# A change to a kernel

A Trainium2 kernel in raw Bass. Each change is traced through the code before it is run; then its result is given, and at the end why.

## The inputs

From the reference program:

~~~python
D_MODEL = 1024
BATCH = 1
SEQ = 256
DEPTH = 2
HEAD_DIM = 64
ATTN_SCALE = HEAD_DIM ** -0.5
ROPE_THETA = 10000.0
Q_BLOCK = 128
NEG_INF = -1e30
NORM_EPS = 1e-6
A_HEADS = D_MODEL // (4 * HEAD_DIM)
A_KV_HEADS = max(1, A_HEADS // 2)
A_WINDOW = 128
B_HEADS = D_MODEL // (4 * HEAD_DIM)
B_KV_HEADS = 1
CMP_STRIDE = 16
CMP_LEN = 2 * CMP_STRIDE
CMP_HIDDEN = 4 * HEAD_DIM
SLC_LEN = 64
SLC_TOPK = 16
NSA_WINDOW = 512
SLC_FORCED_SCORE = 1e9
C_HEAD_DIM = 128
C_HEADS = D_MODEL // (2 * C_HEAD_DIM)
CONV_WIDTH = 4
GDN_CHUNK = 64
D_FF_RAW = -(-8 * D_MODEL // 3)
D_FF = -(-D_FF_RAW // 256) * 256
A_Q = A_HEADS * HEAD_DIM
A_KV = A_KV_HEADS * HEAD_DIM
B_Q = B_HEADS * HEAD_DIM
B_KV = B_KV_HEADS * HEAD_DIM
B_GATES = 3 * B_HEADS
C_QK = C_HEADS * C_HEAD_DIM
MIX_WIDTH = A_Q + B_Q + C_QK
IN_SPLITS = (A_Q, A_KV, A_KV, B_Q, B_KV, B_KV, B_KV, B_KV, B_KV, B_KV, B_GATES, 3 * C_QK, C_QK, C_HEADS, C_HEADS)
IN_WIDTH = sum(IN_SPLITS)
N_HEADS = 16
A_HEADS_2 = 8
def setup_inputs(seed=0):
    out = dict(first_inputs(seed))
    for name, value in second_inputs(seed + 1).items():
        if name != "x":
            out[name + "_2"] = value
    return out
def setup_inputs(seed=0):
    import zlib
    import numpy as np
    out = dict(_drawn_inputs(seed))
    spreads = {}
    factors = {'attn_sinks': 5.828,
     'cmp_pe_k': 8.0,
     'cmp_pe_v': 3.861,
     'idx_k_norm_2': 3.211,
     'ffn_norm_2': 2.752,
     'conv_b_2': 2.769,
     'final_norm_2': 2.835}
    for name, (base, spread) in spreads.items():
        noise = np.random.default_rng([zlib.crc32(name.encode()), seed]).standard_normal(out[name].shape)
        drawn = base * np.exp(spread * noise) if base else spread * noise
        out[name] = jnp.asarray(drawn.astype(out[name].dtype))
    for name, factor in factors.items():
        out[name] = (out[name] * factor).astype(out[name].dtype)
    return out
~~~

## The kernel

This version passes the check below. Parts that the changes do not touch are left out, as marked.

~~~python
import concourse.bass as bass
from concourse import mybir
from contextlib import ExitStack
F32 = mybir.dt.float32
F32R = mybir.dt.float32r
ALU = mybir.AluOpType
ACT = mybir.ActivationFunctionType
AX = mybir.AxisListType
P = 128
S = 256
QT = S // P
D = 1024
KT = D // P
HD = 64
NG = 4
# ... lines 16 to 18 left out
CH = 512
HALF = KT * CH // 2
AHEAD = 3
ADA_L = 6 * D // CH
ADA = L1 * ADA_L
ADA_FIRST = 2 * D // CH
SLOTS = 3
# ... lines 26 to 63 left out
def hybrid_then_mixture(nc, xT, c, vec1, vec2, consts, dist, table, ada, w_mix, w_tok, w_cmp, w_out, w_gu, w_dn,
# ... lines 65 to 70 left out
    ada_at = []
# ... lines 72 to 89 left out
    def ada_chunks(n):
        for _ in range(n):
            if late_ada(len(ada_at)):
                ada_at.extend([None] * (2 + ADA_FIRST))
            ada_at.append(count["chunk"])
            chunk_end.append(("sums", len(ada_at)))
            count["chunk"] += 1
    def late_ada(m):
        return ADA_L - 2 <= m < ADA_L + ADA_FIRST or m >= ADA - 2
    NEXT_ADA = (1, 3, 5, 7)
    IN_ADA = (2, 4)
    UP, DOWN, OUT = ["columns"] * 11, ["down"] * 8, ["columns"] * 2
    ada_chunks(ADA_FIRST)
    for l in range(L1):
# ... lines 104 to 108 left out
        phase(f"gu{l}", UP)
# ... lines 110 to 119 left out
    ada_at.extend([None] * 2)
    ada_alone = [m for m in range(ADA) if ada_at[m] is None]
    late = [u for l in range(L1) for u in range(phases[f"out{l}"]["u0"], phases[f"out{l}"]["u0"] + AHEAD)]
    norm_input = [None, "out0", "dn0", "out1", "dn1", None, "o0", "down0", "o1", "down1"]
    in_place = 4
    split_norms = [n for n in range(len(norm_input) - 1) if n != in_place]
    norm_end = [KT * (n + 1 - (n >= in_place)) for n in range(len(norm_input))]
    ctx = ExitStack()
    with ctx:
# ... lines 129 to 133 left out
        ring = sb("ring", [P, SLOTS, KT * CH])
# ... lines 135 to 138 left out
        sizes = dict(ring=4 * SLOTS * KT * CH, h=4 * KT * S, mix=4 * KT * S, lg=4 * DEPTH * NG * S)
# ... lines 140 to 144 left out
        c_silu = sb("c_silu", [P, KT])
# ... lines 146 to 152 left out
        pT = sb("pT", [P, 2, QT, NG * P])
# ... lines 154 to 167 left out
        w_lo = split_part("w_lo", "ring", 0, SLOTS, KT * CH)
# ... lines 169 to 174 left out
        def view(at, *shape):
            size = 1
            for n in shape:
                size *= n
            flat = arena[:, at:at + size]
            if len(shape) == 1:
                return flat
            if len(shape) == 2:
                return flat.rearrange("p (a b) -> p a b", a=shape[0])
            return flat.rearrange("p (a b c) -> p a b c", a=shape[0], b=shape[1])
# ... lines 185 to 204 left out
        XT = view(16384, NCH, P)
        T1 = view(17408, NCH, P)
        U = view(3072, NCH, GD)
        wT = view(512, GH, P)
        st = view(12800, GH, GD)
        z = view(19456, QT, GH * GD)
        tokp = view(20480, QT, TOKW)
        gB = view(13312, NCH, P)
        sq_tok = view(17408, NCH, GD)
        o_n = view(15360, NCH, GD)
        raw = view(21056, 8, S)
        dist_sb = view(21056, 2, BIAS_W)[0:33]
        tab_rows = view(21824, 2, BIAS_W)[0:16]
        rot = view(14336, 7, S)
# ... lines 219 to 226 stand in the diff
        wi = view(6400, QT, 16)
        max8 = view(6432, 8)
        rel = mix[:, :, :].rearrange("p (a s) n -> p a s n", a=2)
        score, work, selm = h[:, 0:2, :], h[:, 2:4, :], h[:, 4:6, :]
        bank = ctx.enter_context(nc.psum_tensor("bank", [P, 8, 512], F32))
        def vec(l, name):
            at, n = V1[name]
            return v1[:, l, at:at + n]
        def vec_b(l, name):
            at, n = V2[name]
            return v2[:, l, at:at + n]
        def const(name):
            at, n = CN[name]
            return cn[:, at:at + n]
# ... lines 241 to 244 left out
        def along(ap, n):
            return ap.rearrange("p (m a) -> p m a", a=1).to_broadcast([ap.shape[0], ap.shape[1], n])
# ... lines 247 to 251 left out
        slot_in = [sem(f"slot_in{s}") for s in range(SLOTS)]
        gemm_ready = sem("gemm_ready")
        gemm_freed = sem("gemm_freed")
        c_ready = sem("c_ready")
        x_ready = sem("x_ready")
        acc_ready = sem("acc_ready")
        mod_ready = sem("mod_ready")
        late_in = sem("late_in")
        mod_read = sem("mod_read")
        sq_ready = sem("sq_ready")
        ssq_ready = sem("ssq_ready")
        std_ready = sem("std_ready")
# ... lines 264 to 340 left out
        def hybrid_units(l):
# ... lines 342 to 352 left out
            for qt in range(QT):
# ... lines 354 to 362 left out
                us.append(dict(
                    q=[rot[r, 3 + t, qs] for t, r in heads],
                    k=[rot[r, 5 if r is LO else 6, 0:w] for _, r in heads], w=w,
                    bias=causal, sink=None, gate=gates[1],
                    pv=[(0, 4, lambda kt: tokp[:, kt, 2 * HD:3 * HD])], start=False, end=False, qs=qs, evac=evac))
                us.append(dict(
                    q=[rot[r, 3 + t, qs] for t, r in heads],
                    k=[rot[r, 6 if r is LO else 5, 0:w] for _, r in heads], w=w,
# ... lines 371 to 402 left out
        def _(sp):
            sp.dma_start(c_in[:, :], c).then_inc(c_loaded, 16)
            def load(n, src, size):
                if n >= SLOTS:
                    kind, value = chunk_end[n - SLOTS]
                    sp.wait_ge(gemm_ready if kind == "event" else acc_ready, value)
                sp.dma_start(ring[:, n % SLOTS, 0:size], src).then_inc(slot_in[n % SLOTS], 16)
            def load_phase(name, src, per_chunk, size):
                ph = phases[name]
                n0, e0, chunks = ph["n0"], ph["e0"], ph["chunks"]
                turns = (chunks - SLOTS) // SLOTS if per_chunk else 0
                for j in range(min(SLOTS, chunks)):
                    load(n0 + j, src[j], size)
                if turns > 1:
                    with sp.Fori(0, turns) as i:
                        for j in range(SLOTS):
                            sp.wait_ge(gemm_ready, i * (SLOTS * per_chunk) + e0 + per_chunk * (j + 1))
                            sp.dma_start(ring[:, (n0 + j) % SLOTS, 0:size].rearrange("p (a n) -> p a n", a=1),
                                         src[bass.ds(i * SLOTS + SLOTS + j, 1)].rearrange("a p n -> p a n"))\
                                .then_inc(slot_in[(n0 + j) % SLOTS], 16)
                    done = SLOTS * (turns + 1)
# ... lines 424 to 427 left out
            full = KT * CH
            def load_ada(m):
                load(ada_at[m], ada[m], full)
            for l in range(L1):
                if l == 0:
# ... lines 433 to 439 left out
                    for m in range(2, ADA_FIRST):
                        load_ada(m)
                m = ADA_L * l + ADA_FIRST
                for j, at in enumerate(phases[f"in{l}"]["at"]):
# ... lines 444 to 448 left out
                    if j in IN_ADA:
                        load_ada(m + IN_ADA.index(j))
# ... lines 451 to 460 left out
                load_phase(f"gu{l}", w_gu[l], 4, full)
# ... lines 462 to 480 left out
            sp.wait_ge(h_ready, norm_end[-1])
# ... lines 482 to 484 left out
        def _(pe):
            def chunk_in(n):
                pe.wait_ge(slot_in[n % SLOTS], 16 * (n // SLOTS + 1))
# ... lines 488 to 530 left out
            def columns_chunk(name, nn, j, src, first=None, after=None):
                for part in range(2):
                    u = phases[name]["u0"] + 2 * nn + part
                    half_in(u)
                    w = split_half(u, CH // 2)
                    if first is not None and j + part == 0:
# ... lines 537 to 545 left out
            def tokens_chunk(name, nn, j):
                for part in range(2):
                    u = phases[name]["u0"] + 2 * nn + part
                    half_in(u)
                    w = split_half(u, CH // 2)
                    for qt in range(QT):
                        if part == 0:
                            tile_free(name, j + qt)
                        last = token_tile(bank[:, (j + qt) % 4, CH // 2 * part:CH // 2 * (part + 1)], w, 0, CH // 2,
                                          (hi_T, h_lo), qt)
                        if part == 1 or qt == QT - 1:
                            last.then_inc(gemm_ready, 1)
            def norm_sums(n):
                for k in range(KT):
                    if k % 2 == 0:
                        pe.wait_ge(sq_ready, 4 * n + k // 2 + 1)
                    last = nc.tensor.matmul(bank[:, 7, 0:S], const("ones"), h[:, k, :],
                                            start=(k == 0), stop=(k == KT - 1))
                last.then_inc(ssq_ready, 1)
            def modulations(m0, m1):
                for m in range(m0, m1):
# ... lines 567 to 573 stand in the diff
            def attention(name, m_next=None):
                u0, u1 = stages[name]
                def scores(u):
                    U = units[u]
                    if u >= 2:
                        pe.wait_ge(logits_done, u - 1)
                    for s in range(NG):
                        last = nc.tensor.matmul(bank[:, 2 * (u % 2) + s // 2, (s % 2) * S:(s % 2) * S + U["w"]],
                                                U["q"][s], U["k"][s], start=True, stop=True)
                    last.then_inc(scores_ready, 1)
                def transposes(u):
                    pe.wait_ge(probs_ready, u + 1)
                    if u >= 1:
                        pe.wait_ge(pt_ready, u)
                    for kt, n in key_tiles(u):
# ... lines 589 to 592 left out
                def values(u):
# ... lines 594 to 598 left out
                    for lo, hi, v in U["pv"]:
                        for kt, n in tiles:
                            last = nc.tensor.matmul(
                                bank[0:HD, 6, lo * P:hi * P], v(kt), pT[0:n, u % 2, kt, lo * P:hi * P],
# ... lines 603 to 606 left out
                for u in range(u0, u1):
                    if m_next and u == u0 + 2:
                        modulations(m_next, m_next + 1)
# ... lines 610 to 632 left out
            def delta_net(l, m_next):
# ... lines 634 to 649 left out
                for lv in range(LEVELS):
                    if lv == 3:
                        modulations(m_next, m_next + 1)
                    pe.wait_ge(mb_ready, l * LEVELS + lv + 1)
                    for half in range(2):
                        if lv:
                            pe.wait_ge(x_upd, l * 2 * LEVELS + 2 * (lv - 1) + half + 1)
                        for i in range(4):
                            ch = 4 * half + i
                            last = nc.tensor.matmul(bank[:, half, i * P:i * P + P], MbT[:, lv % 2, ch, :],
                                                    X[:, ch, :] if lv else ident, start=True, stop=True)
                        last.then_inc(t1_ready, 1)
                    for half in range(2 if lv else 0):
                        pe.wait_ge(t1_copied, l * 2 * (LEVELS - 1) + 2 * (lv - 1) + half + 1)
                        for i in range(4):
                            ch = 4 * half + i
                            if lv < LEVELS - 1:
                                nc.tensor.matmul(bank[:, 2 + half, i * P:i * P + P], XT[:, ch, :], T1[:, ch, :],
                                                 start=True, stop=True)
                            last = nc.tensor.matmul(bank[:, 4 + half, i * P:i * P + P], T1[:, ch, :], XT[:, ch, :],
# ... lines 670 to 696 left out
                modulations(m_next + 1, m_next + 2)
# ... lines 698 to 701 left out
                pe.wait_ge(mix_ready, done)
                for nn in range(2):
                    columns_chunk(name, nn, 4 * nn, (hi_T, mix_lo))
            def up(name, first, m_next=None):
                ph = phases[name]
                u0, t0 = ph["u0"], ph["t0"]
                def one(j, split, free):
                    for part in range(2):
                        pe.wait_ge(w_lo_ready, split + part)
                        w = split_half(u0 + 2 * j + part, CH // 2)
                        if j + part == 0:
                            pe.wait_ge(gemm_freed, free + 1)
                            first_tiles(w, (hi_T, h_lo), first)
                            continue
                        for m in range(2):
                            pe.wait_ge(gemm_freed, free + 2 * part + m)
                            channel_tile(bank[:, 2 * part + m, 0:S], w, m * P, (hi_T, h_lo)).then_inc(gemm_ready, 1)
                turns = 11 // SLOTS
                pe.wait_ge(gemm_freed, t0)
                with pe.Fori(0, turns) as i:
# ... lines 722 to 729 stand in the diff
                for j in range(KT):
                    if name == "dn0" and j in NEXT_ADA:
                        m = ADA_L + NEXT_ADA.index(j)
                        if m == ADA_L:
                            pe.wait_ge(mod_read, 2)
                        modulations(m, m + 1)
                    tile_free(name, j)
                    for part in range(2):
                        if j == 0:
                            pe.wait_ge(hidden_ready, done - (5 if part == 0 else 0))
                        u = ph["u0"] + 2 * j + part
                        half_in(u)
                        wh, wl = split_half(u, P)
                        for k in range(FT // 2):
# ... lines 744 to 753 left out
            pe.wait_ge(std_ready, 1)
            modulations(0, ADA_FIRST)
            n = 0
            for l in range(L1):
# ... lines 758 to 762 left out
                m = ADA_L * l + ADA_FIRST
# ... lines 764 to 771 left out
                for nn in range(5):
                    if l == 0 and nn == 2:
                        pe.wait_ge(consts_in, 16 * 2)
                    columns_chunk(f"in{l}", nn, 4 * nn, (hi_T, h_lo), norm_end[n] - KT, rotate)
                modulations(m, m + 1)
# ... lines 777 to 787 left out
                modulations(m + 1, m + 2)
# ... lines 789 to 791 left out
                for kv in range(2):
                    nn = phases[f"cmp{l}"]["n0"] + kv
                    chunk_in(nn)
                    w = ring[:, nn % SLOTS, :].rearrange("p (k n) -> p k n", k=CMP_PAIRS)
# ... lines 796 to 803 left out
                        log_decays(l)
                pe.wait_ge(hid_ready, l + 1)
                w2k = vec(l, "w2k").rearrange("p (a n) -> p a n", a=2)
                w2v = vec(l, "w2v").rearrange("p (a n) -> p a n", a=2)
                for ht in range(2):
                    nc.tensor.matmul(bank[:, 6, 0:N_CMP], w2k[:, ht, :], hid[:, 0, ht, :], start=(ht == 0), stop=(ht == 1))
                for ht in range(2):
                    last = nc.tensor.matmul(bank[0:N_CMP, 6, 64:64 + HD], hid[:, 1, ht, :], w2v[:, ht, :],
                                            start=(ht == 0), stop=(ht == 1))
                last.then_inc(kc_ps_ready, 1)
                modulations(m + 2, m + 3)
                pe.wait_ge(kc_ready, l + 1)
                pe.wait_ge(gt_copied, 13 * l + 6)
                pe.wait_ge(g_arg, 4 * l + 4)
                attention(f"hybrid{l}", m + 3)
# ... lines 819 to 825 stand in the diff
            n += 1
            for l, name in enumerate(("even", "odd")):
                norm_sums(n)
                j = 0
                for nn, kind in enumerate(phases[name]["kinds"]):
                    if kind == "tokens":
                        tokens_chunk(name, nn, j)
                        j += 2
                    else:
                        columns_chunk(name, nn, j, (hi_T, h_lo), norm_end[n] - KT)
                        j += 4
                if l == 0:
                    tile_free("tail", 0)
                    for part in range(2):
                        u = phases["tail"]["u0"] + part
# ... lines 841 to 871 left out
                up(f"up{l}", norm_end[n + 1] - KT)
# ... lines 873 to 876 left out
        def _(act):
            ch = Chain(act, act_chain)
            def norm_squares(n):
# ... lines 880 to 892 left out
                nc.scalar.activation(std[:, :], bank[:, 7, 0:S], ACT.Sqrt, bias=const("eps"), scale=1.0 / D)\
                    .then_inc(std_ready, 1)
                if ph:
                    high(ahead[-1])
            def norm_high(n, shift=None):
                for k in range(KT):
                    act.wait_ge(hn_ready, KT * split_norms.index(n) + k + 1)
                    if shift is None:
# ... lines 901 to 904 left out
            def high(u, turn=None, late_now=False):
# ... lines 906 to 909 left out
                if part == 0:
                    act.wait_ge(slot_in[slot], arrived if turn is None else turn * 16 + arrived)
                if u >= AHEAD:
                    used = halves[u - AHEAD][3]
                    act.wait_ge(gemm_ready, used if turn is None else turn * (4 * SLOTS) + used)
                nc.scalar.activation(w_hi[:, u % AHEAD, 0:size], ring[:, slot, part * size:(part + 1) * size], ACT.Copy)\
# ... lines 916 to 922 left out
            def attention(name):
                u0, u1 = stages[name]
                def exps(u):
# ... lines 926 to 930 left out
                    if U["sink"] is not None:
                        last = nc.scalar.activation(esink[:, b, :], esink[:, b, :], ACT.Exp)
                    last.then_inc(exps_done, 1)
                def copy_pt(u):
# ... lines 935 to 937 left out
                    for kt, m in key_tiles(u):
                        last = nc.scalar.activation(pT[0:m, u % 2, kt, :], bank[0:m, 4 + kt, :], ACT.Copy)
# ... lines 940 to 969 left out
            def delta_net(l):
# ... lines 971 to 981 left out
                for lv in range(1, LEVELS):
                    for half in range(2):
                        act.wait_ge(t1_ready, l * 2 * LEVELS + 2 * lv + half + 1)
                        nc.scalar.activation(T1[:, 4 * half:4 * half + 4, :],
                                             bank[:, half, :].rearrange("p (a n) -> p a n", a=4), ACT.Copy)\
# ... lines 987 to 989 left out
                for half in range(2):
                    nc.scalar.activation(U[:, 4 * half:4 * half + 4, :],
                                         bank[:, half, :].rearrange("p (a n) -> p a n", a=4), ACT.Copy)
# ... lines 993 to 1019 left out
            nc.scalar.activation(c_silu[:, :], c_in[:, :], ACT.Silu).then_inc(c_ready, 1)
# ... lines 1021 to 1028 left out
            for l in range(L1):
# ... lines 1030 to 1073 left out
                ph = phases[f"gu{l}"]
                def gate_chunk(j, turn=None):
                    step = 0 if turn is None else turn * (4 * SLOTS)
                    chunk = j if turn is None else turn * SLOTS + j
# ... lines 1078 to 1084 left out
                turns = 11 // SLOTS
                with act.Fori(0, turns) as i:
                    for j in range(SLOTS):
                        gate_chunk(j, i)
                for j in range(SLOTS * turns, 11):
# ... lines 1090 to 1094 left out
            for l, name in enumerate(("even", "odd")):
# ... lines 1096 to 1100 left out
                for nn, kind in enumerate(phases[name]["kinds"]):
                    if kind == "tokens":
                        half = 0 if nn in (2, 4) else 1
                        high(u0 + 2 * nn + AHEAD)
                        for qt in range(QT):
                            take(name, j, vv2[:, qt, CH * half:CH * half + CH], bank[:, j % 4, :])
# ... lines 1107 to 1142 left out
                ph = phases[f"up{l}"]
                cw = vec_b(l, "conv_w").rearrange("p (j t) -> p j t", j=3)
                cb = vec_b(l, "conv_b")
                def value_chunk(j, turn=None):
                    step = 0 if turn is None else turn * (4 * SLOTS)
                    chunk = j if turn is None else turn * SLOTS + j
# ... lines 1149 to 1151 left out
                    products = (0 if turn is None else turn * (2 * SLOTS)) + FT * l + 2 * j + 1
                    for b in range(2):
                        act.wait_ge(gemm_ready, step + ph["e0"] + 4 * j + 2 * b + 2)
                        act.wait_ge(act_ready, products)
                        for half in range(2):
                            at = 4 * j + 2 * b + half if turn is None else turn * (4 * SLOTS) + 4 * j + 2 * b + half
                            at = slice(at, at + 1) if turn is None else bass.ds(at, 1)
                            last = nc.scalar.activation(cv[:, b, half, :], bank[:, 2 * b + half, 0:S], ACT.Identity,
# ... lines 1160 to 1166 left out
                with act.Fori(0, turns) as i:
                    for j in range(SLOTS):
                        value_chunk(j, i)
                for j in range(SLOTS * turns, 11):
# ... lines 1171 to 1174 left out
        def _(dve):
            V = nc.vector
            ch = Chain(dve, dve_chain)
            def rms(n):
                dve.wait_ge(std_ready, n + 1)
                ch(V.reciprocal(rstd[:, :], std[:, :]))
            def normalise_tile(k, scale, out, sig):
                V.scalar_tensor_tensor(out=out[:, k, :], in0=x[:, k, :], scalar=scale[:, k:k + 1], in1=rstd[:, :],
                                       op0=ALU.mult, op1=ALU.mult).then_inc(sig, 1)
# ... lines 1184 to 1187 left out
            def normalise(n, scale, shift=None):
# ... lines 1189 to 1192 left out
                for k in range(KT):
                    dve.wait_ge(h_hi_ready, KT * split_norms.index(n) + k + 1)
                    if shift is None:
                        ins = V.tensor_tensor(h_lo[:, k, :], h[:, k, :], hi_T[:, k, :].bitcast(F32), ALU.subtract)
                    else:
                        ins = V.scalar_tensor_tensor(out=h_lo[:, k, :], in0=h[:, k, :], scalar=shift[:, k:k + 1],
                                                     in1=hi_T[:, k, :].bitcast(F32), op0=ALU.add, op1=ALU.subtract)
# ... lines 1200 to 1204 left out
            def low(u, turn=None):
# ... lines 1206 to 1209 left out
                dve.wait_ge(w_hi_ready, u + 1 if turn is None else turn * (2 * SLOTS) + u + 1)
                V.tensor_tensor(w_lo[:, n % SLOTS, at], ring[:, n % SLOTS, at], w_hi[:, u % AHEAD, 0:size].bitcast(F32),
# ... lines 1212 to 1221 left out
            def attention(name, steps=()):
                u0, u1 = stages[name]
                def logits(u):
# ... lines 1225 to 1230 left out
                    ch(V.scalar_tensor_tensor(out=out, in0=s_ps, scalar=SCALE, in1=U["bias"], op0=ALU.mult, op1=ALU.add))
                    if U.get("sel") is not None:
                        ch(V.tensor_tensor(out, out, U["sel"], ALU.add))
                    red = V.tensor_reduce(out=negm[:, b, :], in_=out, op=ALU.max, axis=AX.X, negate=True)
                    if U["sink"] is not None:
                        ch(red)
                        ch(V.scalar_tensor_tensor(out=negm[:, b, :], in0=U["sink"], scalar=-1.0, in1=negm[:, b, :],
                                                  op0=ALU.mult, op1=ALU.min))
                        red = V.tensor_tensor(esink[:, b, :], U["sink"], negm[:, b, :], ALU.add)
                    red.then_inc(logits_done, 1)
                def recip(u):
                    U, b = units[u], u % DEPTH
                    dve.wait_ge(exps_done, u + 1)
                    if U["sink"] is not None:
                        ch(V.tensor_tensor(sums[:, b, :], sums[:, b, :], esink[:, b, :], ALU.add))
                    r = V.reciprocal(rec[:, b, :], sums[:, b, :])
                    if U["gate"] is not None:
                        ch(r)
                        r = V.tensor_tensor(rec[:, b, :], rec[:, b, :], U["gate"], ALU.mult)
# ... lines 1250 to 1276 left out
            def softplus(l):
                ch(V.tensor_tensor(ga3, tokp[:, :, A_COL:A_COL + 4], over(vec(l, "dt"), QT), ALU.add))
                ch(V.tensor_scalar(relu, ga, 0.0, None, ALU.max))
                ch(V.scalar_tensor_tensor(out=small[:, 80:88], in0=ga, scalar=-1.0, in1=ga, op0=ALU.mult, op1=ALU.min))
# ... lines 1281 to 1284 left out
                V.tensor_scalar(ga, ga, 1.0, None, ALU.add).then_inc(g_arg, 1)
                dve.wait_ge(g_fun, 4 * l + 2)
                ch(V.tensor_tensor(relu, relu, ga, ALU.add))
                ch(V.scalar_tensor_tensor(out=g.rearrange("p (c h) -> p c h", c=QT),
                                          in0=relu.rearrange("p (c h) -> p c h", c=QT), scalar=-1.0, in1=over(ea, QT),
                                          op0=ALU.mult, op1=ALU.mult))
                V.tensor_copy(gB, along(g, P)).then_inc(g_ready, 1)
                dve.wait_ge(gt_copied, 13 * l + 4)
                for qk in range(2):
                    ch(V.tensor_tensor(sq_tok, tok[:, qk], tok[:, qk], ALU.mult))
                    last = V.tensor_reduce(out=rqk[:, NCH * qk:NCH * qk + NCH], in_=sq_tok, op=ALU.add, axis=AX.X)
# ... lines 1296 to 1311 left out
            def operands(l):
                def step0():
                    dve.wait_ge(g_fun, 4 * l + 3)
                    ch(V.reciprocal(rqk, rqk))
                    ch(V.tensor_scalar(rqk[:, 0:NCH], rqk[:, 0:NCH], GD ** -0.5, None, ALU.mult))
                    dve.wait_ge(gt_copied, 13 * l + 6)
                    ch(V.tensor_tensor(qn, tok[:, 0], along(rqk[:, 0:NCH], GD), ALU.mult))
                def step1():
                    ch(V.tensor_tensor(kn, tok[:, 1], along(rqk[:, NCH:2 * NCH], GD), ALU.mult))
                def step2():
                    ch(V.tensor_tensor(vb, tok[:, 2], along(beta, GD), ALU.mult))
                def step3():
                    ch(V.tensor_tensor(kb, kn, along(beta, GD), ALU.mult))
                def step4():
                    dve.wait_ge(g_fun, 4 * l + 4)
                    ch(V.tensor_tensor(Dm, Dm, over(upper, NCH), ALU.mult))
                def step5():
                    ch(V.tensor_tensor(kbg, kb[:, GH:NCH], along(eg[:, GH:NCH], GD), ALU.mult))
                    ch(V.tensor_tensor(kd, kn[:, 0:GH], along(ekd[:, 0:GH], GD), ALU.mult))
                def step6():
                    V.tensor_tensor(qd, qn[:, GH:NCH], along(eg[:, GH:NCH], GD), ALU.mult).then_inc(scaled, 1)
                    dve.wait_ge(scaled, l + 1)
                return [step0, step1, step2, step3, step4, step5, step6]
            def delta_net(l, m_next):
                mix_low(3 * l + 1, slice(0, 4), slice(0, S))
                weigh(m_next)
                for b in range(4):
                    dve.wait_ge(kq_ready, 4 * l + b + 1)
                    ps = bank[:, KQ_BANKS[b], :].rearrange("p (i a n) -> p i a n", i=2, a=2)
                    ch.mark(V.tensor_tensor(MT[:, 2 * b:2 * b + 2], ps[:, :, 0, :], Dm[:, 2 * b:2 * b + 2], ALU.mult))
                    ch.mark(V.tensor_tensor(QKT[:, 2 * b:2 * b + 2], ps[:, :, 1, :], Dm[:, 2 * b:2 * b + 2], ALU.mult))
# ... lines 1343 to 1345 left out
                V.tensor_tensor(MbT[:, 0], MT, over(const("levels")[:, 0:P], NCH), ALU.mult).then_inc(mb_ready, 1)
                for lv in range(LEVELS):
                    for half in range(2):
                        hs = slice(4 * half, 4 * half + 4)
                        if lv == 0:
                            dve.wait_ge(mb_ready, l * LEVELS + 1)
                            dve.wait_ge(t1_ready, l * 2 * LEVELS + half + 1)
                            ps = bank[:, half, :].rearrange("p (a n) -> p a n", a=4)
                            V.tensor_tensor(X[:, hs], over(ident, 4), ps, ALU.subtract)
                            V.tensor_tensor(XT[:, hs], over(ident, 4), MbT[:, 0, hs], ALU.subtract).then_inc(x_upd, 1)
                        else:
                            dve.wait_ge(dx_ready, l * 2 * (LEVELS - 1) + 2 * (lv - 1) + half + 1)
                            if lv < LEVELS - 1:
                                ps = bank[:, 2 + half, :].rearrange("p (a n) -> p a n", a=4)
                                V.tensor_tensor(X[:, hs], X[:, hs], ps, ALU.subtract)
                            ps = bank[:, 4 + half, :].rearrange("p (a n) -> p a n", a=4)
                            V.tensor_tensor(XT[:, hs], XT[:, hs], ps, ALU.subtract).then_inc(x_upd, 1)
                weigh(m_next + 1)
# ... lines 1364 to 1368 left out
                for cc in range(2):
                    dve.wait_ge(o_std, 2 * l + cc + 1)
                    at = slice(152 + GH * cc, 156 + GH * cc)
                    ch(V.reciprocal(small[:, at], small[:, at]))
                    for i in range(GH):
                        last = V.scalar_tensor_tensor(
                            out=o_n[:, GH * cc + i, :], in0=bank[:, 4 + 2 * cc, i * P:i * P + P],
                            scalar=small[:, 152 + GH * cc + i:153 + GH * cc + i],
                            in1=z[:, cc, i * GD:i * GD + GD], op0=ALU.mult, op1=ALU.mult)
                    last.then_inc(on_ready, 1)
                for cc in range(2):
                    cs = slice(cc * P, cc * P + P)
                    dve.wait_ge(mix_hi_ready, 3 * l + cc + 2)
                    V.tensor_tensor(mix_lo[:, 4:8, cs], bank[:, (13 + cc) % 4, :].rearrange("p (a n) -> p a n", a=4),
                                    hi_T[:, 4:8, cs].bitcast(F32), ALU.subtract).then_inc(mix_ready, 1)
            def residual(name, gate):
# ... lines 1385 to 1392 stand in the diff
                        norm_gain(1, 0).then_inc(mod_read, 2)
                        dve.wait_ge(mod_read, 4)
                    dve.wait_ge(gemm_ready, ph["tile_event"][k])
                    ps = bank[:, k % 4, 0:S]
                    if gate is None:
                        ins = V.tensor_tensor(x[:, k, :], x[:, k, :], ps, ALU.add)
                    else:
                        ins = V.scalar_tensor_tensor(out=x[:, k, :], in0=ps, scalar=gate[:, k:k + 1], in1=x[:, k, :],
                                                     op0=ALU.mult, op1=ALU.add)
                    ins.then_inc(gemm_freed, 1)
                    used = range(ph["u0"] + 2 * k, ph["u0"] + 2 * k + 2) if each == 2 else [ph["u0"] + k // 2] * (k % 2)
                    for u in used:
                        if u < ph["u1"] - 1:
# ... lines 1406 to 1420 stand in the diff
                                                 op0=ALU.mult, op1=ALU.add)
                    if k < KT - 1:
                        ch(ins)
                ins.then_inc(acc_ready, 1)
            def highest(qt):
                w = P * (qt + 1)
                mask = const("causal0") if qt == 0 else const("causal1")
                ch(V.tensor_tensor(work[:, 0, 0:w], score[:, qt, 0:w], mask, ALU.add))
                for r in range(8):
                    ch(V.max(max8, work[:, r % 2, 0:w]))
                    ch(V.match_replace(work[:, (r + 1) % 2, 0:w], max8, work[:, r % 2, 0:w], -3e38))
                ch(V.tensor_scalar(selm[:, qt, 0:w], work[:, 0, 0:w], -2e38, NEG, ALU.is_gt, ALU.mult))
            def modulation(l, m0, m1, read=None):
                at = MOD_COL + 4 * ADA_L * l
                ins = V.tensor_tensor(mod[:, l, 4 * m0:4 * m1], bank[:, 7, at + 4 * m0:at + 4 * m1],
                                      vec(l, "ada_b")[:, 4 * m0:4 * m1], ALU.add)
# ... lines 1437 to 1441 left out
            def norm_gain(l, part):
                return V.scalar_tensor_tensor(out=gain[:, l, part, :], in0=mod[:, l, 24 * part + 8:24 * part + 16],
                                              scalar=1.0, in1=vec(l, ("norm_mix", "norm_ffn")[part]),
                                              op0=ALU.add, op1=ALU.mult)
            V.memset(conv_in[:, :, 0:3], 0.0).then_inc(act_ready, 1)
            dve.wait_ge(act_ready, 1)
            dve.wait_ge(c_ready, 1)
            for m in range(ADA_FIRST):
                if m == 2:
                    rms(0)
                weigh(m)
            n = 0
            for l in range(L1):
                if l:
                    ch(V.memset(conv_in[:, :, 0:3], 0.0))
                if l == 0:
                    dve.wait_ge(first_in, 16 * 3)
                    low(0)
                    dve.wait_ge(mod_ready, ADA_FIRST)
                    modulation(0, 0, ADA_FIRST)
# ... lines 1462 to 1464 left out
                m = ADA_L * l + ADA_FIRST
# ... lines 1466 to 1469 left out
                for t in range(6):
                    if t == 2:
                        weigh(m)
                    dve.wait_ge(gemm_freed, t0 + t + 1)
                    dve.wait_ge(rot_ready, 6 * l + t + 1)
                    ch.mark(V.tensor_tensor(tmp[:, 0, :], raw[:, t, :], const("cos"), ALU.mult))
                    ch(V.tensor_tensor(tmp[:, 1, :], bank[:, 4 + t % 2, 0:S], const("sin"), ALU.mult))
                    V.tensor_tensor(rot[:, t, :], tmp[:, 0, :], tmp[:, 1, :], ALU.add).then_inc(rope_done, 1)
# ... lines 1478 to 1480 left out
                weigh(m + 1)
                dve.wait_ge(gemm_freed, t0 + 8)
                for kv, pe_name in enumerate(("pe_k", "pe_v")):
                    for two, rows in enumerate((LO, HI)):
                        base = raw[rows, 6 + kv, :].rearrange("p (n q a) -> p a q n", q=8, a=2)[:, two]
                        for hf in range(2):
                            last = V.tensor_tensor(
                                xpe[rows, kv, 8 * hf:8 * hf + 8, :], base[:, :, hf:hf + N_CMP],
                                along(vec(l, pe_name)[rows, 8 * hf:8 * hf + 8], N_CMP), ALU.add)
                    last.then_inc(xpe_ready, 1)
                cw = vec(l, "conv").rearrange("p (j t) -> p j t", j=4)
                for part in range(3):
                    dve.wait_ge(gemm_freed, t0 + 8 + 4 * part + 4)
                    for tap in range(4):
                        if tap:
                            ch.wait()
                        for t in range(4 * part, 4 * part + 4):
                            src, wt = conv_in[:, t, tap:tap + S], cw[:, tap, t:t + 1]
                            if tap == 0:
                                ins = V.tensor_scalar(conv[:, t, :], src, wt, None, ALU.mult)
                            else:
                                ins = V.scalar_tensor_tensor(out=conv[:, t, :], in0=src, scalar=wt, in1=conv[:, t, :],
                                                             op0=ALU.mult, op1=ALU.add)
# ... lines 1504 to 1508 left out
                ch(V.tensor_scalar(small[:, 0:32], small[:, 0:32], 1.0, None, ALU.add))
                ch(V.reciprocal(small[:, 0:32], small[:, 0:32]))
                softplus(l)
                weigh(m + 2)
                decays(l)
                weigh(m + 3)
                attention(f"hybrid{l}", operands(l))
                delta_net(l, m + 4)
                dve.wait_ge(mod_ready, m + 6)
                modulation(l, ADA_FIRST, ADA_L - 2)
# ... lines 1519 to 1521 left out
                normalise(n + 1, gain[:, l, 1, :], mod[:, l, 24:32])
                ph = phases[f"gu{l}"]
                def gate_chunk(j, turn=None):
                    step = 0 if turn is None else turn * (4 * SLOTS)
                    tiles = 0 if turn is None else turn * (2 * SLOTS)
                    for b in range(2):
                        dve.wait_ge(sg_ready, tiles + FT * l + 2 * j + b + 1)
                        dve.wait_ge(gemm_ready, step + ph["e0"] + 4 * j + 2 * b + 2)
                        at = 2 * j + b if turn is None else turn * (2 * SLOTS) + 2 * j + b
                        at = slice(at, at + 1) if turn is None else bass.ds(at, 1)
                        V.tensor_tensor(act_T[:, at, :], sg[:, b, :].rearrange("p (a n) -> p a n", a=1),
                                        bank[:, 2 * b + 1, 0:S].rearrange("p (a n) -> p a n", a=1), ALU.mult)\
                            .then_inc(gemm_freed, 2)
                        low(ph["u0"] + 2 * j + b + AHEAD, turn)
# ... lines 1536 to 1553 stand in the diff
            normalise_into(n, const("final1"), x, x_ready)
            low(phases["dn1"]["u1"] - 1 + AHEAD)
            n += 1
            for l, name in enumerate(("even", "odd")):
                normalise(n, vec_b(l, "norm_attn"))
                for u in range(phases[name]["u0"], phases["tail" if l == 0 else name]["u1"]):
                    low(u + AHEAD)
                if l == 0:
                    dve.wait_ge(ki_std, 1)
                    ch(V.reciprocal(rstd[:, :], std[:, :]))
                    V.scalar_tensor_tensor(out=qk2[:, 24, :], in0=qk2[:, 24, :], scalar=const("knorm"), in1=rstd[:, :],
                                           op0=ALU.mult, op1=ALU.mult).then_inc(ki_ready, 1)
                    ch(V.tensor_scalar(wi, wi, 16 ** -0.5, None, ALU.mult))
                    for i in range(QT * 4):
                        qt, g, w = i // 4, i % 4, P * (i // 4 + 1)
                        dve.wait_ge(ix_relu, i + 1)
                        for s in range(NG):
                            col = wi[:, qt, NG * g + s:NG * g + s + 1]
                            src = rel[:, i % 2, s, 0:w]
                            if g == 0 and s == 0:
                                ins = V.tensor_scalar(score[:, qt, 0:w], src, col, None, ALU.mult)
                            else:
                                ins = V.scalar_tensor_tensor(out=score[:, qt, 0:w], in0=src, scalar=col,
                                                             in1=score[:, qt, 0:w], op0=ALU.mult, op1=ALU.add)
# ... lines 1578 to 1588 left out
                ph = phases[f"up{l}"]
                cw = vec_b(l, "conv_w").rearrange("p (j t) -> p j t", j=3)
                def value_chunk(j, turn=None):
                    step = 0 if turn is None else turn * (4 * SLOTS)
                    tiles = 0 if turn is None else turn * (2 * SLOTS)
                    for b in range(2):
                        dve.wait_ge(cv_ready, tiles + FT * l + 2 * j + b + 1)
                        for tap in (1, 0):
                            shift = 2 - tap
                            for half in range(2):
                                at = 4 * j + 2 * b + half
                                at = slice(at, at + 1) if turn is None else bass.ds(turn * (4 * SLOTS) + at, 1)
                                if tap == 0:
                                    dve.wait_ge(tap_done, step + 2 * FT * l + 4 * j + 2 * b + half + 1)
                                V.scalar_tensor_tensor(out=cv[:, b, half, shift:S], in0=bank[:, 2 * b + half, 0:S - shift],
                                                       scalar=cw[:, tap, at], in1=cv[:, b, half, shift:S],
                                                       op0=ALU.mult, op1=ALU.add)\
                                    .then_inc(tap_done if tap else gemm_freed, 1)
                        low(ph["u0"] + 2 * j + b + AHEAD, turn)
                    for b in range(2):
# ... lines 1609 to 1611 left out
                        at = slice(at, at + 1) if turn is None else bass.ds(turn * (2 * SLOTS) + at, 1)
                        V.tensor_tensor(act_T[:, at, :], sg[:, b, :].rearrange("p (a n) -> p a n", a=1),
                                        cv[:, b, 0, :].rearrange("p (a n) -> p a n", a=1), ALU.mult).then_inc(act_ready, 1)
                    hidden_low(j if turn is None else turn * SLOTS + j,
                               (0 if turn is None else turn * SLOTS) + 11 * (L1 + l) + j + 1)
                with dve.Fori(0, turns) as i:
                    for j in range(SLOTS):
                        value_chunk(j, i)
                for j in range(SLOTS * turns, 11):
# ... lines 1621 to 1625 left out
        def _(pool):
            ch = Chain(pool, pool_chain)
            G = nc.gpsimd
            def attention(name):
                u0, u1 = stages[name]
                for u in range(u0, u1):
                    U, b, w = units[u], u % DEPTH, units[u]["w"]
                    pool.wait_ge(rec_ready, u + 1)
                    out = lg[:, b, :, 0:w]
                    ins = G.tensor_tensor(out, out, along(rec[:, b, :], w), ALU.mult)
                    if U.get("valid") is not None:
                        ch(ins)
                        ins = G.tensor_tensor(out, out, U["valid"], ALU.mult)
                    ins.then_inc(probs_ready, 1)
            def low(u):
                n, part, size, _ = halves[u]
                at = slice(part * size, (part + 1) * size)
# ... lines 1643 to 1648 stand in the diff
                for u in range(u0, u1):
                    low(u)
                attention(f"hybrid{l}")
                if l == 0:
                    pool.wait_ge(consts_in, 16 * 2)
                pool.wait_ge(gemm_freed, phases[f"in{l}"]["t0"] + 22)
                z4 = z.rearrange("p c (h n) -> p (c h) n", h=GH)
                G.tensor_tensor(z4, z4, over(vec(l, "gnorm"), NCH), ALU.mult).then_inc(z_scaled, 1)
                pool.wait_ge(mb_ready, l * LEVELS + 1)
                for lv in range(1, LEVELS):
                    if lv >= 2:
                        pool.wait_ge(x_upd, l * 2 * LEVELS + 2 * (lv - 1))
                    lm = const("levels")[:, lv * P:lv * P + P]
                    G.tensor_tensor(MbT[:, lv % 2], MT, over(lm, NCH), ALU.mult).then_inc(mb_ready, 1)
                for u in range(phases[f"out{l}"]["u0"], phases[f"out{l}"]["u0"] + AHEAD):
# ... lines 1664 to 1672 stand in the diff
    import numpy as np
    f = np.float32
    i, j = np.arange(P)[:, None], np.arange(P)[None, :]
    parts = {}
    inv = (f(1) / (f(10000.0) ** (np.arange(0, HD, 2, dtype=f) / f(HD)))).astype(f)
    ang = (np.arange(S, dtype=f)[:, None] * inv[None, :]).astype(f)
    parts["cos"] = np.tile(np.cos(ang).T, (4, 1))
    parts["sin"] = np.tile(np.sin(ang).T, (4, 1))
    parts["ident"] = i == j
    parts["rot"] = (j % HD >= HD // 2) * (i == j - HD // 2) * 1.0 - (j % HD < HD // 2) * (i == j + HD // 2) * 1.0
    parts["ones"] = np.ones((P, P))
    parts["halves"] = i // HD == j // HD
    parts["upper"] = i <= j
    parts["strict"] = i < j
    parts["levels"] = np.concatenate([(i // (2 * b) == j // (2 * b)) & (i // b % 2 == 0) & (j // b % 2 == 1)
# ... lines 1688 to 1710 left out
def kernel(**inputs):
# ... lines 1712 to 1720 left out
    def halved(w):
        return np.stack([np.concatenate([pack(w[:, c:c + CH // 2]), pack(w[:, c + CH // 2:c + CH])], axis=1)
                         for c in range(0, w.shape[1], CH)])
# ... lines 1724 to 1754 left out
    parts.update(final1=cols(a["final_norm"]), final2=cols(a["final_norm_2"]),
                 knorm=np.concatenate([knorm, knorm])[:, None])
# ... lines 1757 to 1761 left out
    arrays = dict(
        xT=a["x"][0].T.reshape(KT, P, S).transpose(1, 0, 2), c=cols(a["c"][0]),
        vec1=np.stack(vec1, axis=1), vec2=np.stack(vec2, axis=1), consts=consts, dist=dist, table=table,
        ada=np.concatenate([chunks(a["ada_w"][l], CH) for l in range(L1)]), w_mix=np.stack(w_mix), w_tok=np.stack(w_tok),
# ... lines 1766 to 1783 left out
~~~

## The check

Each version is built for the chip and then run in the instruction-level simulator with its race detector on. The run must end, and the outputs must be finite and agree with the reference within bounds. A version can fail by a data race, a semaphore race, a deadlock, NaN or inf, wrong values, a read of memory that it has not written, or a refusal by the build. The simulator fills memory that was never written with NaN and refuses most reads of bytes that still belong to an earlier tile. The race detector takes semaphore waits and drains, with what follows from them, as order. Queue order serves between TensorE's matmuls and transposes, except in the row-tile case below; on another engine it does not order a compute instruction's write after an earlier compute instruction's read, whatever the distance. It also counts as data races, when nothing orders them, two engines on one PSUM bank and 32-partition quadrant, reads included; two matmuls from different row tiles of one tiling mode into one bank and quadrant; and two Pool instructions in which different Q7 cores both read or both write the same 16 partitions, the cores being counted from each operand's start partition. A wait on an engine's compute instruction covers its earlier compute instructions. Most reads of SBUF or PSUM bytes last written under another tensor's name are refused, padding included.

## Change 1, to the kernel above

~~~diff
--- before.py
+++ after.py
@@ -219,8 +219,8 @@
         xpe = view(16384, 2, CMP_PAIRS * N_CMP).rearrange("p a (k n) -> p a k n", k=CMP_PAIRS)
         tmp = sg
         acc = view(18432, 2, CH)
-        late_sums = view(18432, CH)
         ada_late = view(19008, KT, CH)
+        late_sums = pT[:, :, 0, :]
         qk2 = view(0, 25, S)
         vv2 = view(12800, QT, 1024)
         bias2 = view(14912, 2, 16, S)
@@ -567,7 +567,7 @@
                     pe.wait_ge(acc_ready, m + 1)
                     for t in range(4):
                         at = MOD_COL + 4 * m + t
-                        sums_m = acc[:, m % 2, :] if ada_at[m] is not None else late_sums
+                        sums_m = acc[:, m % 2, :] if ada_at[m] is not None else late_sums[:, m % 2, :]
                         last = nc.tensor.matmul(bank[:, 7, at:at + 1], sums_m[:, t * P:t * P + P],
                                                 const("ones")[:, 0:1], start=True, stop=True)
                     last.then_inc(mod_ready, 1)
@@ -722,8 +722,8 @@
                     for j in range(SLOTS):
                         one(j, i * (2 * SLOTS) + u0 + 2 * j + 1, i * (4 * SLOTS) + t0 + 4 * j - 3)
                 for j in range(SLOTS * turns, 11):
-                    if m_next:
-                        modulations(m_next + j - SLOTS * turns, m_next + j - SLOTS * turns + 1)
+                    if m_next and j == SLOTS * turns:
+                        modulations(m_next, m_next + 1)
                     one(j, u0 + 2 * j + 1, t0 + 4 * j - 3)
             def down(name, done):
                 ph = phases[name]
@@ -819,7 +819,9 @@
                 delta_net(l, m + 4)
                 projection(f"out{l}", 3 * (l + 1))
                 norm_sums(n + 1)
-                up(f"gu{l}", norm_end[n + 1] - KT, m + 6)
+                pe.wait_ge(std_ready, n + 2)
+                modulations(m + 6, m + 7)
+                up(f"gu{l}", norm_end[n + 1] - KT, m + 7)
                 down(f"dn{l}", 11 * (l + 1))
                 n += 2
             norm_sums(n)
@@ -1385,8 +1387,6 @@
                 ph = phases[name]
                 each = 2 if ph["kinds"][0] == "down" else 1
                 for k in range(KT):
-                    if name == "dn0" and k in NEXT_ADA[:-1]:
-                        weigh(ADA_L + 1 + NEXT_ADA.index(k))
                     if name == "dn0" and k == KT - 1:
                         dve.wait_ge(mod_ready, ADA_L + ADA_FIRST)
                         modulation(1, 0, ADA_FIRST)
@@ -1406,15 +1406,10 @@
                             low(u + AHEAD)
             def weigh(m):
                 at = ada_at[m]
-                if at is None:
-                    dve.wait_ge(late_in, 16 * (ada_alone.index(m) + 1))
-                    dve.wait_ge(mod_ready, m)
-                    w, out = ada_late, late_sums
-                else:
-                    dve.wait_ge(slot_in[at % SLOTS], 16 * (at // SLOTS + 1))
-                    if m >= 2:
-                        dve.wait_ge(mod_ready, m - 1)
-                    w, out = ring[:, at % SLOTS, :].rearrange("p (k n) -> p k n", k=KT), acc[:, m % 2, :]
+                dve.wait_ge(slot_in[at % SLOTS], 16 * (at // SLOTS + 1))
+                if m >= 2:
+                    dve.wait_ge(mod_ready, m - 1)
+                w, out = ring[:, at % SLOTS, :].rearrange("p (k n) -> p k n", k=KT), acc[:, m % 2, :]
                 ch(V.tensor_scalar(out, w[:, 0, :], c_silu[:, 0:1], None, ALU.mult))
                 for k in range(1, KT):
                     ins = V.scalar_tensor_tensor(out=out, in0=w[:, k, :], scalar=c_silu[:, k:k + 1], in1=out,
@@ -1536,18 +1531,13 @@
                     hidden_low(j if turn is None else turn * SLOTS + j,
                                (0 if turn is None else turn * SLOTS) + 11 * l + j + 1)
                 turns = 11 // SLOTS
-                weigh(m + 6)
                 with dve.Fori(0, turns) as i:
                     for j in range(SLOTS):
                         gate_chunk(j, i)
                 for j in range(SLOTS * turns, 11):
-                    if j == SLOTS * turns:
-                        weigh(m + 7)
                     gate_chunk(j)
                 dve.wait_ge(mod_ready, m + 8)
                 modulation(l, ADA_L - 2, ADA_L, mod_read)
-                if l == 0:
-                    weigh(ADA_L)
                 residual(f"dn{l}", mod[:, l, 40:48])
                 n += 2
             dve.wait_ge(vec2_in, 16)
@@ -1643,6 +1633,16 @@
                 pool.wait_ge(w_hi_ready, u + 1)
                 G.tensor_tensor(w_lo[:, n % SLOTS, at], ring[:, n % SLOTS, at], w_hi[:, u % AHEAD, 0:size].bitcast(F32),
                                 ALU.subtract).then_inc(w_lo_ready, 1)
+            def weigh(m):
+                pool.dma_start(ada_late, ada[m].rearrange("p (k n) -> p k n", k=KT)).then_inc(late_in, 16)
+                pool.wait_ge(late_in, 16 * (ada_alone.index(m) + 1))
+                ch(G.tensor_tensor(ada_late, ada_late, along(c_silu, CH), ALU.mult))
+                for half in (KT // 2, KT // 4):
+                    ch(G.tensor_tensor(ada_late[:, 0:half], ada_late[:, 0:half], ada_late[:, half:2 * half], ALU.add))
+                pool.wait_ge(mod_ready, m - 1)
+                G.tensor_tensor(late_sums[:, m % 2, :], ada_late[:, 0, :], ada_late[:, 1, :], ALU.add).then_inc(acc_ready, 1)
+                pool.wait_ge(acc_ready, m + 1)
+            pool.wait_ge(c_ready, 1)
             for l in range(L1):
                 u0, u1 = phases[f"in{l}"]["u0"] + (AHEAD if l else 1), phases[f"tok{l}"]["u1"]
                 pool.wait_ge(w_lo_ready, u0)
@@ -1664,9 +1664,7 @@
                     low(u)
                 pool.wait_ge(mix_ready, 3 * (l + 1))
                 for m in ada_alone[(2 + ADA_FIRST) * l:(2 + ADA_FIRST) * (l + 1)]:
-                    if m > ada_alone[(2 + ADA_FIRST) * l]:
-                        pool.wait_ge(acc_ready, m)
-                    pool.dma_start(ada_late, ada[m].rearrange("p (k n) -> p k n", k=KT)).then_inc(late_in, 16)
+                    weigh(m)
             for name in ("even", "odd"):
                 attention(name)
 def shape_constants():
~~~

### Trace

1. Hunks in order.
- H1: `late_sums` leaves `view(18432, CH)` and becomes `pT[:, :, 0, :]`, shape [128, 2, 512], inside `pT`.
- H2: PE `modulations` reads `late_sums[:, m % 2, :]` for late m and writes bank 7.
- H3: `up` runs one `modulations(m_next)`, at j = 9 only.
- H4: PE gains `pe.wait_ge(std_ready, n + 2)` and `modulations(m + 6, m + 7)` after `norm_sums(n + 1)`; `up` gets m + 7.
- H5: DVE `residual` drops the `weigh` calls of dn0.
- H6: DVE `weigh` drops the late branch with its `late_in` and `mod_ready` waits.
- H7: DVE drops `weigh(m + 6)`, `weigh(m + 7)`, `weigh(ADA_L)`.
- H8: Pool gains `weigh`: a DMA into `ada_late`, arithmetic in place, a write to `late_sums`, an `acc_ready` increment, and `pool.wait_ge(c_ready, 1)`.
- H9: the Pool loop calls `weigh(m)` in place of the bare DMA.

2. Indices. ADA_L = 6144/512 = 12, ADA_FIRST = 4, and ADA = 24 for L1 = 2 (`norm_input` names out0 to dn1). `late_ada` holds for 10..15 and 22, 23. `ada_alone` = [10, 11, 12, 13, 14, 15, 22, 23]. Pool takes slice [0:6] at l = 0 and [6:12] = [22, 23] at l = 1. DVE still weighs 0..3, then m..m+5 with m = 4 (4..9) and m = 16 (16..21). Each of the 24 indices has exactly one producer, and DVE never meets `at` None.

3. Order of `acc_ready` increments: can two engines' increments be confused? Pool's first increment (m = 10) follows `pool.wait_ge(mix_ready, 3)`. The last `mix_ready` increments of the layer come at the end of DVE `delta_net`, after `weigh(m_next + 1)` = weigh(9), so the count is 10 by then. Pool waits `acc_ready >= m + 1` after each own increment, giving 11..16 in turn. DVE weigh(16) lies after `dve.wait_ge(mod_ready, 16)` in `residual("dn0")`, which needs PE modulations(15), which waited `acc_ready >= 16`. For l = 1, `mix_ready >= 6` follows weigh(21), then Pool gives 23 and 24. Every wait value has one increment that meets it. The ring waits of kind "sums" use values up to 10 and 17..22, all from DVE.

4. Deadlock? `weigh` waits `mod_ready >= m - 1`, that is modulations 0..m-2 complete.
- m = 10 needs 9 increments, m = 11 needs 10; PE ran modulations(8) and (9) in `delta_net`.
- PE modulations(10) waits `acc_ready >= 11`; Pool needs only `mix_ready`, its DMA and `mod_ready >= 9`. None depends on later PE work.
- m = 12 needs `mod_ready >= 11`: modulations(10), before `up`.
- m = 13 needs 12: modulations(11) at j = 9, which waits `acc_ready >= 12`, already given by weigh(11).
- m = 14 needs 13: modulations(12) in `down("dn0")` at j = 1. m = 15 needs modulations(13) at j = 3. PE at j = 5 waits `acc_ready >= 15`, at j = 7 for 16. Pool depends only on earlier PE steps.
- Pool's layer-1 `low` work comes after weigh(15), which completes by dn0 j = 7, ahead of in1.
- `std_ready >= n + 2` with n = 0 is 2, the Sqrt of norm 1, which follows `ssq_ready` from the `norm_sums(1)` just issued. No cycle forms.

5. Bank 7 at the new position of modulations(10). ACT's Sqrt reads `bank[:, 7, 0:S]` and increments `std_ready`; the added wait orders the matmul after it. DVE reads bank 7 in `modulation(l, ADA_FIRST, ADA_L - 2)`, after `dve.wait_ge(mod_ready, m + 6)` = 10. The Trainium skill, "PSUM — Partial Sum Buffer", states that two engines on one bank and quadrant collide even at disjoint columns. Is that DVE read ordered before the PE write? The read stands before lines 1519 to 1521 and `normalise(n + 1, ...)`. Norm 1 takes its input from "out0", whose residual uses the gate from `mod` just computed, and the DVE flow places that residual between the read and `normalise`. PE `norm_sums(1)` waits `sq_ready`, which rests on the updated x. The call itself is in left-out lines 1519 to 1521. From the printed `norm_input` the chain is DVE read, residual `gemm_freed`, ACT squares, `sq_ready`, PE, and a wait on a DVE instruction covers its earlier ones. `norm_sums(1)` itself writes bank 7 at that point in the passing code and needs the same order; modulations(10) is issued after it on TensorE.

6. modulations(11) at j = 9: DVE's next bank 7 read waits `mod_ready >= m + 8` = 12. modulations(12) waits `mod_read >= 2`, given by that read. DVE's read for layer 1 waits `mod_ready >= 16`. All ordered by semaphores.

7. `late_sums` slots in `pT`. Slot m % 2 is written by Pool and last read by modulations(m - 2); `pool.wait_ge(mod_ready, m - 1)` covers it. Earlier users of `pT` are ACT `copy_pt` writes and PE `values` reads in hybrid attention. PE `values` precede modulations(8), and `mod_ready >= 9` covers them; those reads waited for ACT's copies. The bytes are written and read under the name `pT`. Later: ACT `copy_pt` of hybrid1 follows PE transposes issued after modulations(15), so a wait on them covers the reads; the waits are in lines 935 to 937, left out. `copy_pt` rewrites `pT[0:m, u % 2, kt, :]` before `values` reads `pT[0:n]`. The same holds for 22, 23 against "even". The dtype default of `sb` is left out; `pT` comes from the same helper as `ring`, which is f32 by `sizes`.

8. `ada_late` = arena 19008..23104. It overlaps, among others, `acc` slot 1 (18944..19456), `z`, `tokp`, `raw`. The first DMA keeps its old guard, `mix_ready >= 3`, after DVE's last `z` read. Does it overwrite `acc[:, 1]` before modulations(9) reads it? That matmul is issued at line 697, and `mix_lo[:, 4:8]` reads banks filled by later PE work in `delta_net` via `mix_hi_ready`; the DMA position is unchanged from the passing code. Later DMAs follow `pool.wait_ge(acc_ready, m + 1)`, the completion of the last Pool read. The last use for l = 0 ends with `acc_ready` = 16. Layer 1 writers of `raw`, `tokp`, `z`, `acc` follow PE in1 or `mod_ready >= 16`, both after modulations(15).

9. Pool arithmetic. `late_in` waits are 16, 32, up to 128, one DMA in flight each. `along(c_silu, CH)` broadcasts [128, 8] to [128, 8, 512], matching `ada_late`. Halving: 0:4 += 4:8, then 0:2 += 2:4, then 0 + 1 into `late_sums`; all eight terms are summed. `ch` chains each read-after-write. All operands are SBUF and start at partition 0, so each Q7 core keeps its own 16 partitions. `c_silu` is covered by `c_ready >= 1`. Broadcast operands via `along` already appear on Pool in `attention`. Only the fp32 summation order changes.

10. Removed waits. DVE's `late_in` and `mod_ready >= m` waits guarded only the removed reads and the old `late_sums`. DVE weigh(16) writes `acc[:, 0]` after `mod_ready >= 15`; arena 18432..18944 is no longer shared with late sums. weigh(17) writes `acc[:, 1]`, overlapping `ada_late`, after `mod_ready >= 16`, which implies Pool's weigh(15) is complete.

11. Weighing. No printed line shows a race, a miscount or a cycle. The riskiest new access is modulations(m + 6) into bank 7, closed against ACT by `pe.wait_ge(std_ready, n + 2)` and against DVE through `sq_ready`. Next is the Pool write into `pT`, closed by `pool.wait_ge(mod_ready, m - 1)`. The version is expected to pass.

Verdict before the run: it passes the check (chance of passing: 77 in 100).

### Result

The version passed the check.

## Why change 1 passed

A near version failed with a data race:

~~~text
PsumBankConflict: PSUM bank conflict (core 0): Activation READ(bank) and the earlier PE WRITE(bank) both use PSUM bank 7, partitions 0-31, and nothing orders them: the earlier instruction is PE instruction #1295 and engine Activation is only synchronized with PE instructions through #1291.
Prior Instruction I-1948 :  PE Matmult out=[dt.float32@bank_set+3883:[[4096, 128], [1, 1]]] in=[dt.float32@cn_set:[[2894, 128], [1, 1]], dt.float32@pT_set+384:[[2048, 128], [1, 128]]] start_tensor_calc=True stop_tensor_calc=True tile_size=(128, 128) tile_position=(0, 0)  update:S[mod_ready]++1
[cut]
~~~

From that version to this one:

~~~diff
--- before.py
+++ after.py
@@ -718,6 +718,4 @@
                             channel_tile(bank[:, 2 * part + m, 0:S], w, m * P, (hi_T, h_lo)).then_inc(gemm_ready, 1)
                 turns = 11 // SLOTS
-                if m_next:
-                    modulations(m_next, m_next + 1)
                 pe.wait_ge(gemm_freed, t0)
                 with pe.Fori(0, turns) as i:
@@ -726,5 +724,5 @@
                 for j in range(SLOTS * turns, 11):
                     if m_next and j == SLOTS * turns:
-                        modulations(m_next + 1, m_next + 2)
+                        modulations(m_next, m_next + 1)
                     one(j, u0 + 2 * j + 1, t0 + 4 * j - 3)
             def down(name, done):
@@ -822,5 +820,7 @@
                 projection(f"out{l}", 3 * (l + 1))
                 norm_sums(n + 1)
-                up(f"gu{l}", norm_end[n + 1] - KT, m + 6)
+                pe.wait_ge(std_ready, n + 2)
+                modulations(m + 6, m + 7)
+                up(f"gu{l}", norm_end[n + 1] - KT, m + 7)
                 down(f"dn{l}", 11 * (l + 1))
                 n += 2
~~~

The tightest place is the new position of `modulations(m + 6, m + 7)`. Its four matmuls write `bank[:, 7, at:at + 1]` right after `norm_sums(n + 1)`, while ScalarE reads `bank[:, 7, 0:S]` for the Sqrt. The Trainium skill, "PSUM — Partial Sum Buffer", states the rule: two engines on one bank and quadrant collide even at disjoint columns. The check counts this too.

The near version called `modulations(m_next, m_next + 1)` at the head of `up`, with no wait on ScalarE. Its message names a PE matmul with an input from `pT_set`, which holds `late_sums`, and the update `mod_ready`, against an Activation read of bank 7. ScalarE is synchronized only through #1291; the matmul is #1295, four later, which fits the `ssq_ready` matmul followed by the four of `modulations`. The reader's instruction line is cut from the message; the Sqrt is the only printed ScalarE read of bank 7, and the version that waits on its increment passes.

`pe.wait_ge(std_ready, n + 2)` closes this: the Sqrt increments `std_ready`, reaching 2 for n = 0 and 4 for n = 2, and the matmuls follow. In the original kernel these modulations stood at j = 9 and j = 10 of `up`, after chunks that needed the normalised `h`, which DVE produces only after `dve.wait_ge(std_ready, n + 1)` in `rms`. A run on a chip: not run.

The trace in hindsight. Step 5 decided it: it named `pe.wait_ge(std_ready, n + 2)` as the order against the Sqrt on bank 7, the conflict that the near version shows. Several steps rested on left-out lines: step 5 on the residual of "out0" lying between DVE's bank 7 read and `sq_ready`; step 7 on the waits of `copy_pt` and the dtype of `pT`; step 8 on the PE path from modulations(9) to `mix_hi_ready`. The pass settles these doubts for the simulator's checks only.

To carry over. When a TensorE write into a PSUM bank is moved to an earlier point, list every other engine's read of that bank near the new point, disjoint columns included, and find the semaphore wait that orders each pair.
